# A change to a kernel

A Trainium2 kernel in raw Bass. Each change is traced through the code before it is run; then its result is given, and at the end why.

## The inputs

From the reference program:

~~~python
D_MODEL = 2048
BATCH = 1
SEQ = 256
DEPTH = 1
DEC_BATCH = 8
DEC_SEQ = 8
PAST_LEN = 2048
PAGE_SIZE = 128
N_META = 16
CHUNK = 128
M_HEADS = 4
M_DK = 256
M_DV = 256
M_WIDTH = M_HEADS * M_DV
C_WIDTH = 1024
CONV_W = 3
D_FF = 4 * D_MODEL
EPS = 1e-6
D_IN = 2 * M_HEADS * M_DK + 2 * M_WIDTH + 2 * M_HEADS + 3 * C_WIDTH + 2 * D_MODEL
kernel_name = 'hybrid_mlstm_shortconv_decode_step'
_drawn_inputs = setup_inputs
def setup_inputs(seed: int = 0) -> dict:
    key = jax.random.key(seed)
    ks = jax.random.split(key, 20)
    nrm = lambda kk, shape, scale: jax.random.normal(kk, shape, jnp.float32) * scale
    f_off = 2 * M_HEADS * M_DK + M_WIDTH + M_HEADS
    b_in = nrm(ks[0], (DEPTH, D_IN), 0.02)
    b_in = b_in.at[:, f_off:f_off + M_HEADS].add(jnp.linspace(3.0, 6.0, M_HEADS))
    return {
        'x_prompt': nrm(ks[1], (BATCH, SEQ, D_MODEL), 1.0),
        'x_sample': nrm(ks[2], (DEC_BATCH, DEC_SEQ, D_MODEL), 1.0),
        'state_mlstm_C': nrm(ks[3], (DEPTH, DEC_BATCH, M_HEADS, M_DK, M_DV), 0.5),
        'state_mlstm_n': nrm(ks[4], (DEPTH, DEC_BATCH, M_HEADS, M_DK), 0.5),
        'state_mlstm_m': nrm(ks[5], (DEPTH, DEC_BATCH, M_HEADS), 1.0),
        'state_conv': nrm(ks[6], (DEPTH, DEC_BATCH, CONV_W - 1, C_WIDTH), 1.0),
        'meta_tokens': nrm(ks[7], (N_META, D_MODEL), 1.0),
        'g_mix': 1.0 + nrm(ks[8], (DEPTH, D_MODEL), 0.02),
        'w_in': nrm(ks[9], (DEPTH, D_MODEL, D_IN), D_MODEL ** -0.5),
        'b_in': b_in,
        'w_conv': nrm(ks[10], (DEPTH, CONV_W, C_WIDTH), CONV_W ** -0.5),
        'p_a': nrm(ks[11], (DEPTH, M_WIDTH, D_MODEL), M_WIDTH ** -0.5),
        'p_b': nrm(ks[12], (DEPTH, C_WIDTH, D_MODEL), C_WIDTH ** -0.5),
        'w_o': nrm(ks[13], (DEPTH, D_MODEL, D_MODEL), D_MODEL ** -0.5),
        'g_ffn': 1.0 + nrm(ks[14], (DEPTH, D_MODEL), 0.02),
        'w_up': nrm(ks[15], (DEPTH, D_MODEL, D_FF), D_MODEL ** -0.5),
        'w_down': nrm(ks[16], (DEPTH, D_FF, D_MODEL), D_FF ** -0.5),
        'g_final': 1.0 + nrm(ks[17], (D_MODEL,), 0.02),
    }
def setup_inputs(seed=0):
    import zlib
    import numpy as np
    out = dict(_drawn_inputs(seed))
    spreads = {}
    factors = {'g_ffn': 3.676, 'g_final': 2.826}
    for name, (base, spread) in spreads.items():
        noise = np.random.default_rng([zlib.crc32(name.encode()), seed]).standard_normal(out[name].shape)
        drawn = base * np.exp(spread * noise) if base else spread * noise
        out[name] = __import__('jax').numpy.asarray(drawn.astype(out[name].dtype))
    for name, factor in factors.items():
        out[name] = (out[name] * factor).astype(out[name].dtype)
    return out
~~~

## The kernel

This version passes the check below. Parts that the changes do not touch are left out, as marked.

~~~python
from contextlib import ExitStack
import concourse.bass as bass
from concourse import mybir
F32 = mybir.dt.float32
F32R = mybir.dt.float32r
ALU = mybir.AluOpType
ACT = mybir.ActivationFunctionType
P = 128
ds = bass.ds
EPS = 1e-6
BIG = 1e30
FAR = 3e38
RING = 4
LEAD = 3
UK = 4
GC = 256
GB = GC // P
WPITCH = GC + 16
def build(nc, x_prompt, x_sample, state_C, state_n, state_m, state_conv, meta, g_mix, w_in, b_in,
# ... lines 20 to 22 left out
    _, SEQ, D = x_prompt.shape
    NB, DS, _ = x_sample.shape
    _, _, H, DK, DV = state_C.shape
    NMETA = meta.shape[0]
    CW = w_conv.shape[2]
    TAPS = w_conv.shape[1]
    FF = w_up.shape[2]
    T0 = NMETA
    TP = NMETA + SEQ
    TS = NB * DS
    T = TP + TS
    TO = T - T0
    KB = D // P
# ... lines 36 to 60 left out
    NU = D // (P * UK)
    NMG = D // GC
    NCH = FF // D
# ... lines 64 to 66 left out
    U_MERGE = U_HEAD + UH * H
# ... lines 68 to 76 left out
    TZ, ZP = T - TZ0, TP - TZ0
# ... lines 78 to 80 left out
    G_WO = G_MERGE + 4 * NMG
    G_FF = G_WO + NMG
    with ExitStack() as ctx:
        def sem(name):
            return ctx.enter_context(nc.semaphore(name))
        def tile(stack, name, shape, dt=F32):
            return stack.enter_context(nc.sbuf_tensor(name, shape, dt))
# ... lines 88 to 90 left out
        xT = tile(ctx, "x_T", [P, KB, TO])
# ... lines 92 to 94 left out
        ones = tile(ctx, "ones", [P, P])
        rbc = tile(ctx, "r_bc", [P, T])
        biasT = tile(ctx, "bias_T", [P, NB1 + NB2])
        vecT = tile(ctx, "vec_T", [P, 3 * KB + TAPS * CW // P])
        VG, VF, VL, VC = 0, KB, 2 * KB, 3 * KB
        tmp = tile(ctx, "tmp", [P, GB, T])
        spart = tile(ctx, "sum_sq_halves", [P, 2, 3])
        ssum = tile(ctx, "mean_sq_cols", [P, 3])
        rcol = tile(ctx, "r_cols", [P, 3])
        rtmp = tile(ctx, "r_tmp", [P, 3])
# ... lines 105 to 107 left out
        sqacc = tile(ctx, "sq_acc", [P, GB, TO])
# ... lines 109 to 127 left out
        with ExitStack() as st:
# ... lines 129 to 146 left out
            m0 = tile(st, "m0_row", [H, NB])
# ... lines 148 to 188 left out
        with ExitStack() as st:
            mgh = tile(st, "merged_high", [P, KB, T], F32R)
# ... lines 191 to 196 left out
            mgl = tile(st, "merged_low", [P, KB, T], F32R)
        sga, sgb = tmp[:, :, 0:TO], sqacc[:]
        hT = sqacc
        with ExitStack() as st:
            uh = tile(st, "u_high", [P, KB, T], F32R)
            ul = tile(st, "u_low", [P, KB, T], F32R)
            yo = tile(st, "y_out", [P, 3, D])
            ur = tile(st, "u_relu", [P, GB, TO])
            uq = tile(st, "u_squared", [P, GB, TO])
        ps = ctx.enter_context(nc.psum_tensor("ps", [P, 8, 512], F32))
        ACC = [ps[:, 0:2, :], ps[:, 2:4, :], ps[:, 6:8, :]]
        M = [ps[:, 4 + n, :] for n in range(4)]
        HEAD_ACC = [0, 1, 0, 1, 2]
        XBANKS = [ps[:, 4:6, :], ps[:, 6:8, :]]
        XQ, VQ = 4, 2
# ... lines 212 to 218 stand in the diff
        squares = yb[:].rearrange("p k t -> p (k t)")
        landed = [sem(f"raw_landed{s}") for s in range(RING)]
        high_done = sem("high_done")
        low_done = sem("low_done")
        unit_used = sem("unit_used")
        evacuated = sem("evacuated")
# ... lines 225 to 320 left out
        s_r2p = sem("r2_product")
        s_r2 = sem("r2_step")
        s_r2a = sem("r2_root")
        s_uq = sem("u_sq_ready")
        s_uh = sem("u_high_ready")
# ... lines 326 to 343 stand in the diff
        block = ctx.enter_context(nc.Block())
        def three_times(tail):
            return tail.rearrange("p (g t) -> p g t", t=SG).unsqueeze(2).to_broadcast([tail.shape[0], 2, 3, SG])
        def q_blocks(col):
            return qm[:].rearrange("p g (b c) -> p g b c", c=QS)[:, :, :, col:col + DS]
        @block.sync
        def _(sp):
            def first_tokens(half):
                c = slice(2 * P * half, 2 * P * (half + 1))
                in0, in1, in2 = (s_xhalf, s_xtok)[half][0:3]
                sp.dma_start(xtok[NMETA:P, 0, c], x_prompt[0, 0:P - NMETA, c]).then_inc(in0, 16)
                sp.dma_start(xtok[NMETA:NMETA + TS, 2, c],
                             x_sample.rearrange("b t d -> (b t) d")[:, c]).then_inc(in2, 16)
                sp.dma_start(xtok[0:NMETA, 0, c], meta[:, c]).then_inc(in0, 16)
            def first_weights(half):
                k = slice(UH2 * half, UH2 * (half + 1))
                sp.dma_start(raw[:, 0, k], win[:, 0, k, CU:CU + GC]).then_inc((s_whalf, landed[0])[half], 16)
            def tokens(quarter):
                c = slice(D // XQ * quarter, D // XQ * (quarter + 1))
                in0, in1, in2 = s_xtok[3 * quarter:3 * quarter + 3]
                sp.dma_start(xtok[0:NMETA, 0, c], meta[:, c]).then_inc(in0, 16)
                sp.dma_start(xtok[NMETA:P, 0, c], x_prompt[0, 0:P - NMETA, c]).then_inc(in0, 16)
                sp.dma_start(xtok[:, 1, c], x_prompt[0, P - NMETA:2 * P - NMETA, c]).then_inc(in1, 16)
                sp.dma_start(xtok[0:NMETA, 2, c], x_prompt[0, SEQ - NMETA:SEQ, c]).then_inc(in2, 16)
                sp.dma_start(xtok[NMETA:NMETA + TS, 2, c],
                             x_sample.rearrange("b t d -> (b t) d")[:, c]).then_inc(in2, 16)
            def stream(base, s, w, part, col):
                sp.wait_ge(low_done, base + s + 1)
# ... lines 372 to 380 left out
            def small():
                sp.dma_start(brows[0:NB1, :], b_in[0, 0:CG].rearrange("(k p) -> k p", p=P)).then_inc(s_brows, 16)
                sp.dma_start(brows[NB1:, :], b_in[0, CO:].rearrange("(k p) -> k p", p=P)).then_inc(s_brows, 16)
                sp.dma_start(crows[:], state_conv[0].rearrange("b r c -> (b r) c")).then_inc(s_brows, 16)
                sp.dma_start(nrows[:], state_n[0].rearrange("b h d -> (b h) d")).then_inc(s_brows, 16)
# ... lines 386 to 400 left out
            with sp.Fori(0, H) as h:
                for p, (g, u) in enumerate(zip(ORDER, PART)):
                    if g != G_C:
                        stream(U_HEAD + UH * h, p, win, u, (CQ, CK, CV, CB, CO)[g] + GC * h)
                    else:
                        b0, d = NB // 2 * (u // GB), u % GB
                        sp.wait_ge(low_done, U_HEAD + UH * h + p + 1)
                        sp.dma_start(raw[:, p % RING], state_C[0, b0:b0 + NB // 2, ds(h, 1), P * d:P * d + P, :]
                                     .rearrange("b o p e -> p (b o) e")).then_inc(landed[p % RING], 16)
                    if p == 2 * NU:
                        sp.wait_ge(s_out, 16 + 48 * h)
                        sp.dma_start(nin[:], state_n[0, :, ds(h, 1), :].rearrange("b o d -> b (o d)")) \
                            .then_inc(s_nin, 16)
                    if 2 * NU <= p < 3 * NU:
                        b0, d = NB // 2 * (u // GB), u % GB
                        if u == 0:
                            sp.wait_ge(s_rowc, 1)
                            sp.wait_ge(s_outC, 16 + 32 * h)
                        sp.dma_start(Cs[:, b0:b0 + NB // 2, d, :],
                                     state_C[0, b0:b0 + NB // 2, ds(h, 1), P * d:P * d + P, :]
                                     .rearrange("b o p e -> p (b o) e")).then_inc(s_Cin, 16)
            with sp.Fori(1, NMG + 1) as j1:
                first = U_MERGE - 3 * NU + 3 * NU * j1
                for g, col in enumerate((CGA, CGB)):
                    for u in range(NU):
                        stream(first, 4 * g + u, win, u, GC * j1 + (col - GC))
                for g, w in enumerate((wpa, wpb)):
                    for u in range(MW // (P * UK)):
                        stream(first, 8 + 2 * g + u, w, u, GC * j1 + (-GC))
            with sp.Fori(0, NMG) as j:
                for u in range(NU):
                    stream(U_WO + 4 * j, u, wwo, u, GC * j)
            with sp.Fori(0, NCH) as c:
                with sp.Fori(0, NMG) as j:
                    for u in range(NU):
                        stream(U_FF + UCH * c + 4 * j, u, wup, u, D * c + GC * j)
                with sp.Fori(0, NMG) as j:
                    for u in range(NU):
                        stream(U_FF + UCH * c + 4 * NMG + 4 * j, u, wdn, NU * c + u, GC * j)
# ... lines 440 to 446 stand in the diff
            sp.wait_ge(s_outC, 16 + 32 * H)
            sp.wait_ge(s_mout, 32)
            sp.wait_ge(s_cout, 32)
        @block.gpsimd
        def _(pool):
# ... lines 452 to 454 left out
            def gates():
                pool.dma_start(gw[:], w_in[0, :, CG:CG + 32].rearrange("(k p) n -> p k n", p=P)).then_inc(s_gw, 16)
                with nc.allow_non_contiguous_dma(reason="40 numbers"):
                    pool.dma_start(bi[:], b_in[0, CG:CG + H].rearrange("(h o) -> h o", o=1)).then_inc(s_small, 16)
                    pool.dma_start(bf[:], b_in[0, CG + H:CO].rearrange("(h o) -> h o", o=1)).then_inc(s_small, 16)
                    pool.dma_start(m0[:], state_m[0].rearrange("b h -> h b")).then_inc(s_small, 16)
# ... lines 461 to 464 left out
            const(g.memset(ones[:], 1.0))
# ... lines 466 to 510 left out
            pool.wait_ge(s_xT, KB // 4)
# ... lines 512 to 524 left out
            g.tensor_tensor(vst[:, :, DV:DV + 1].rearrange("p g o -> p (g o)"), part_of[:, 0:1].to_broadcast([SK, 2]),
                            part_of[:, 2:3].to_broadcast([SK, 2]), ALU.add).then_inc(s_qmz, 1)
# ... lines 527 to 542 left out
        def _(act):
# ... lines 544 to 577 left out
            def x_high(k0, k1):
                for k in range(k0, k1):
                    act.wait_ge(s_xtr, k // 2 + 1)
                    a.activation(xh[:, k, :], XBANKS[k // 2 % 2][:, k % 2, 0:T], ACT.Copy,
                                 scale=vecT[:, VG + k:VG + k + 1]).then_inc(s_xh, 1)
# ... lines 583 to 666 left out
            with act.Fori(0, H) as h:
# ... lines 668 to 678 left out
                for p in range(UH):
# ... lines 680 to 699 left out
                    if p == 9:
# ... lines 701 to 703 left out
                        for n in range(2):
                            a.activation(kwh[:, n, :], M[0][:, DK * n:DK * n + DK], ACT.Copy,
                                         scale=wkcol[:, n, ds(h, 1)])
                        for n in range(2):
                            ins = a.activation(kst[:, n, :], M[1][0:SK, DK * n:DK * n + DK], ACT.Copy,
                                               scale=wklow[:, n, ds(h, 1)])
# ... lines 710 to 721 left out
                    if p == 13:
# ... lines 723 to 725 left out
                        a.activation(vst[:, :, 0:DV], M[1][0:SK, :].rearrange("p (n e) -> p n e", n=2), ACT.Copy,
                                     scale=part_of[:, 1:2]).then_inc(s_vt, 1)
# ... lines 728 to 757 left out
            def high(k):
# ... lines 759 to 764 left out
                a.activation(hah[:, 2 * k:2 * k + 2, T0:T], ha[:, 2 * k:2 * k + 2, :], ACT.Copy).then_inc(s_hyh, 1)
                a.activation(ybh[:, 2 * k:2 * k + 2, T0:T], yb[:, 2 * k:2 * k + 2, :], ACT.Copy).then_inc(s_hyh, 1)
# ... lines 767 to 771 left out
            def merge(j, extra=()):
                for p in range(12):
# ... lines 774 to 776 left out
                    for pos, g, gate, done, col in ((3, 0, sga, s_sga, BGA), (7, 1, sgb, s_sgb, BGB)):
                        if p == pos:
                            act.wait_ge(evacuated, 2 + G_MERGE + 4 * j + g + 1)
# ... lines 780 to 783 left out
                    if p == 11:
# ... lines 785 to 787 left out
                        a.activation(mgh[:, ds(GB * j, GB), T0:T], sga, ACT.Copy).then_inc(s_mgh, 1)
# ... lines 789 to 792 left out
            with act.Fori(0, NMG // 2) as jj:
                for pair in range(2):
# ... lines 795 to 797 left out
                    act.wait_ge(evacuated, 2 + G_WO + j + 1)
                    act.wait_ge(s_acc, j + 1)
                    a.activation(tmp[:, :, 0:TO], xT[:, ds(GB * j, GB), :], ACT.Square).then_inc(s_x1q, 1)
                    for b in range(GB):
                        ins = a.activation(xh[:, ds(GB * j + b, 1), T0:T], xT[:, ds(GB * j + b, 1), :], ACT.Copy,
                                           scale=vecT[:, ds(VF + GB * j + b, 1)])
                    ins.then_inc(s_x1h, 1)
            a.activation(spart[:, 0], ssum[:], ACT.Sqrt).then_inc(s_tab, 1)
            def root():
                act.wait_ge(s_r2, 2)
                a.activation(rbc[:, 0:TO], tmp[:, 0, 0:TO], ACT.Sqrt).then_inc(s_r2a, 1)
            def ffn(c, first=False, last=False):
                def up(jj, extra=()):
                    for pair in range(2):
# ... lines 812 to 817 left out
                        a.activation(uh[:, ds(GB * j, GB), T0:T], uq[:], ACT.Copy).then_inc(s_uh, 1)
                if first:
                    up(0, {1: root})
                with act.Fori(1 if first else 0, NMG // 2) as jj:
                    up(jj)
                def down(jj, tail):
                    for pair in range(2):
# ... lines 825 to 827 left out
                        if last and not (tail and pair == 1):
                            j = 2 * jj + pair
                            act.wait_ge(evacuated, 2 + G_FF + 2 * NMG * c + NMG + j + 1)
                            act.wait_ge(s_ac2, j + 1)
                            a.activation(tmp[:, :, 0:TO], xT[:, ds(GB * j, GB), :], ACT.Square).then_inc(s_x2q, 1)
                            act.wait_ge(s_x2q, j + 1)
                            for b in range(GB):
                                x2 = xT[:, ds(GB * j + b, 1), :]
                                a.activation(x2, x2, ACT.Copy, scale=vecT[:, ds(VL + GB * j + b, 1)]).then_inc(s_gx, 1)
                with act.Fori(0, NMG // 2 - 1 if last else NMG // 2) as jj:
                    down(jj, False)
                if last:
                    down(NMG // 2 - 1, True)
            ffn(0, first=True)
            with act.Fori(1, NCH - 1) as c:
                ffn(c)
            ffn(NCH - 1, last=True)
# ... lines 845 to 866 stand in the diff
            dve.sem_inc(low_done, RING)
            dve.sem_inc(evacuated, 2)
            for s in (s_ha, s_s, s_cst, s_den, s_cv, s_mgl, s_mgs, s_uq, s_ul, s_nso, s_z, s_yb):
                dve.sem_inc(s, 1)
            v.memset(squart[:], 1.0).then_inc(s_set, 1)
            dve.wait_ge(s_colT, 1)
            v.tensor_copy(vecT[:, 0:KB], ACC[0][:, 0, 0:KB]).then_inc(s_col, 1)
            def split(base, s, w0=T0):
# ... lines 875 to 880 left out
            def root_step(r, x, t, seen, n):
                v.tensor_tensor(t, r, r, ALU.mult).then_inc(seen, 1)
                dve.wait_ge(seen, n + 1)
                v.tensor_tensor(t, t, x, ALU.mult).then_inc(seen, 1)
                dve.wait_ge(seen, n + 2)
                v.tensor_scalar(t, t, -0.5, 1.5, ALU.mult, ALU.add).then_inc(seen, 1)
                dve.wait_ge(seen, n + 3)
                v.tensor_tensor(r, r, t, ALU.mult).then_inc(seen, 1)
                dve.wait_ge(seen, n + 4)
# ... lines 890 to 894 left out
            def x_plain(quarter):
                for k in range(XB * quarter, XB * (quarter + 1), 2):
                    v.tensor_copy(xT[:, k:k + 2, :], XBANKS[k // 2 % 2][:, :, T0:T]).then_inc(s_xT, 1)
            def first_split(half):
                dve.wait_ge((s_half_h, high_done)[half], 1)
                dve.wait_ge((s_whalf, landed[0])[half], 16)
                k = slice(UH2 * half, UH2 * (half + 1))
                v.tensor_tensor(wl[:, 0, k, TZ0:TZ0 + GC], raw[:, 0, k], wh[:, 0, k, TZ0:TZ0 + GC].bitcast(F32),
                                ALU.subtract).then_inc((s_half_l, low_done)[half], 1)
# ... lines 904 to 911 left out
            def sum_squares(quarter):
                c = slice(D // XQ * quarter, D // XQ * (quarter + 1))
                for n, nt in enumerate((P, P, NMETA + TS)):
# ... lines 915 to 919 left out
                    v.scalar_tensor_tensor(squares[0:nt, D // XQ:2 * (D // XQ)], x, 1.0, x, ALU.mult, ALU.mult,
                                           accum_out=squart[0:nt, quarter, n:n + 1]).then_inc(s_sqd, 1)
            def mean_squares():
                dve.wait_ge(s_sq, 3 * (XQ - 1))
                dve.wait_ge(s_sqd, 3)
                v.tensor_tensor(squart[:, 0:2], squart[:, 0:2], squart[:, 2:4], ALU.add).then_inc(s_ms, 1)
                dve.wait_ge(s_ms, 1)
                v.tensor_tensor(ssum[:], squart[:, 0], squart[:, 1], ALU.add).then_inc(s_ms, 1)
                dve.wait_ge(s_ms, 2)
                v.tensor_scalar(ssum[:], ssum[:], 1.0 / D, EPS, ALU.mult, ALU.add).then_inc(s_ms, 1)
            def roots():
                dve.wait_ge(s_ms, 3)
                dve.wait_ge(s_rt, 1)
                v.reciprocal(rcol[:], rcol[:]).then_inc(s_rc, 1)
# ... lines 934 to 952 left out
            scale = rbc[:, 0:T].unsqueeze(1).to_broadcast([P, GB, T])
            scale_z = rbc[:, TZ0:T].unsqueeze(1).to_broadcast([P, GB, TZ])
            scale_o = rbc[:, T0:T].unsqueeze(1).to_broadcast([P, GB, TO])
            def evacuate_conv(i, g, p):
# ... lines 957 to 962 left out
                v.tensor_tensor(tmp[:, :, 0:TZ], ACC[g][:, :, 0:TZ], scale_z, ALU.mult).then_inc(evacuated, 1)
# ... lines 964 to 1208 left out
            def merge(j, extra=()):
                def evacuate_gate(g, gate):
                    dve.wait_ge(unit_used, RING + U_MERGE + 3 * NU * j + 4 * g + 4)
                    v.tensor_tensor(gate, ACC[g][:, :, 0:TO], scale_o, ALU.mult).then_inc(evacuated, 1)
                for p in range(12):
# ... lines 1214 to 1223 left out
                    if p == 9:
                        dve.wait_ge(s_sga, j + 1)
                        dve.wait_ge(unit_used, RING + U_MERGE + 3 * NU * j + 10)
                        v.tensor_tensor(sga, ACC[0][:, :, 0:TO], sga, ALU.mult).then_inc(evacuated, 1)
                    if p == 11:
                        dve.wait_ge(s_sgb, j + 1)
                        dve.wait_ge(unit_used, RING + U_MERGE + 3 * NU * j + 12)
                        v.tensor_tensor(sgb, ACC[1][:, :, 0:TO], sgb, ALU.mult).then_inc(evacuated, 1)
                        dve.wait_ge(evacuated, 2 + G_MERGE + 4 * j + 4)
                        dve.wait_ge(s_hyl, 8)
                        v.tensor_tensor(sga, sga, sgb, ALU.add).then_inc(s_mgs, 2)
# ... lines 1235 to 1240 left out
            v.memset(sqacc[:], 0.0).then_inc(s_acc, 1)
            with dve.Fori(0, NMG // 2) as jj:
                for pair in range(2):
# ... lines 1244 to 1247 left out
                    dve.wait_ge(s_xT, KB // 2)
                    x1 = xT[:, ds(GB * j, GB), :]
                    v.tensor_tensor(x1, ACC[pair][:, :, 0:TO], x1, ALU.add).then_inc(evacuated, 1)
                    dve.wait_ge(s_x1q, j + 1)
                    dve.wait_ge(s_acc, j + 1)
                    v.tensor_tensor(sqacc[:], sqacc[:], tmp[:, :, 0:TO], ALU.add).then_inc(s_acc, 1)
# ... lines 1254 to 1261 left out
            v.tensor_tensor(sqacc[:, 0, :], sqacc[:, 0, :], sqacc[:, 1, :], ALU.add).then_inc(s_r2, 1)
            scale_u = rbc[:, 0:TO].unsqueeze(1).to_broadcast([P, GB, TO])
            def root():
                dve.wait_ge(s_r2p, 1)
                v.tensor_scalar(tmp[:, 0, 0:TO], M[0][:, 0:TO], 1.0 / D, EPS, ALU.mult, ALU.add).then_inc(s_r2, 1)
                dve.wait_ge(s_r2a, 1)
                v.reciprocal(rbc[:, 0:TO], rbc[:, 0:TO]).then_inc(s_r2, 1)
                dve.wait_ge(s_r2, 3)
                root_step(rbc[:, 0:TO], tmp[:, 0, 0:TO], tmp[:, 1, 0:TO], s_r2, 3)
            def ffn(c, first=False, last=False):
                def up(jj, extra=()):
                    for pair in range(2):
# ... lines 1274 to 1280 left out
                        v.scalar_tensor_tensor(ur[:], ACC[pair][:, :, 0:TO], 0.0, scale_u, ALU.max, ALU.mult) \
                            .then_inc(evacuated, 1)
                        dve.wait_ge(evacuated, 2 + G_FF + 2 * NMG * c + j + 1)
# ... lines 1284 to 1287 left out
                        v.tensor_tensor(ul[:, ds(GB * j, GB), T0:T], uq[:], uh[:, ds(GB * j, GB), T0:T].bitcast(F32),
                                        ALU.subtract).then_inc(s_ul, 1)
                if first:
                    up(0, {1: root})
                with dve.Fori(1 if first else 0, NMG // 2) as jj:
                    up(jj)
                def down(jj, tail):
                    for pair in range(2):
# ... lines 1296 to 1300 left out
                        if tail and pair == 1:
                            dve.wait_ge(s_ac2, NMG)
                            v.tensor_tensor(sqacc[:, 0, :], sqacc[:, 0, :], sqacc[:, 1, :], ALU.add).then_inc(s_ac2, 1)
                        if not (tail and pair == 1):
                            dve.wait_ge(unit_used, RING + base + 4 * pair + 4)
# ... lines 1306 to 1321 stand in the diff
                            dve.wait_ge(s_x2q, j + 1)
                            dve.wait_ge(s_ac2, j + 1)
                            v.tensor_tensor(sqacc[:], sqacc[:], tmp[:, :, 0:TO], ALU.add).then_inc(s_ac2, 1)
                with dve.Fori(0, NMG // 2 - 1 if last else NMG // 2) as jj:
                    down(jj, False)
                if last:
                    down(NMG // 2 - 1, True)
            ffn(0, first=True)
            with dve.Fori(1, NCH - 1) as c:
# ... lines 1331 to 1352 stand in the diff
                return pe.matmul(out, lhsT, rhs, start=start, stop=stop)
            pe.sem_inc(unit_used, RING)
            for s in (s_bcp, s_num, s_cup):
                pe.sem_inc(s, 1)
            pe.wait_ge(s_const, 2)
            nv, nb, nc2 = vrows.shape[0], brows.shape[0], crows.shape[0]
            for n in range(WARM):
                pe.transpose(ACC[1][:, 0, 0:P], ident[:], ident[:])
            pe.wait_ge(s_gmix, 16)
            pe.transpose(ACC[0][:, 0, 0:KB], vrows[0:KB, :], ident[0:KB, 0:KB]).then_inc(s_colT, 1)
            def tokens(k):
# ... lines 1364 to 1368 left out
                for b in range(2):
                    for n, nt in enumerate((P, P, NMETA + TS)):
                        c0 = P * (2 * k + b)
                        ins = pe.transpose(XBANKS[k % 2][:, b, P * n:P * n + nt], xtok[0:nt, n, c0:c0 + P],
                                           ident[0:nt, 0:nt])
                ins.then_inc(s_xtr, 1)
            def columns():
                pe.wait_ge(s_brows, 64)
                pe.wait_ge(s_vrows, 48)
                pe.wait_ge(s_xl, KB)
                pe.wait_ge(s_xT, KB // 2)
# ... lines 1380 to 1388 left out
            def scales():
                pe.wait_ge(s_rd, 3)
                pe.wait_ge(s_const, 3)
                for n, nt in enumerate((P, P, NMETA + TS)):
                    ins = product(M[1][:, P * n:P * n + nt], ones[0:nt, :], rdiag[0:nt, n, 0:nt])
                ins.then_inc(s_rm, 1)
            def gates():
                pe.wait_ge(s_ghl, 4)
                for k in range(KB):
# ... lines 1398 to 1410 stand in the diff
                pe.wait_ge(low_done, RING + base + s + 1)
                blocks(s, acc, rh, rl, kb, c0, first, last).then_inc(unit_used, 1)
            def convolution(i):
                for p in range(UCV):
                    if p % 4 == 0:
                        pe.wait_ge(evacuated, 2 * i + p // 4 + 1)
                    unit(UCV * i, p, ACC[p // 4][:, :, 0:TZ], xh, xl, UK * (p % 4), TZ0, p % 4 == 0, p % 4 == 3)
            def first_unit():
                acc = ACC[0][:, :, 0:TZ]
                c = [slice(TZ0 + P * b, TZ0 + P * b + P) for b in range(GB)]
                for half in range(2):
                    ks = range(UH2 * half, UH2 * (half + 1))
                    pe.wait_ge(s_xh, UH2 * (half + 1))
                    pe.wait_ge((s_half_h, high_done)[half], 1)
                    for b in range(GB):
                        for k in ks:
                            product(acc[:, b, :], wh[:, 0, k, c[b]], xh[:, k, TZ0:T], k == 0, False)
                    pe.wait_ge(s_xl, UH2 * (half + 1))
                    for b in range(GB):
                        for k in ks:
                            product(acc[:, b, :], wh[:, 0, k, c[b]], xl[:, k, TZ0:T], False, False)
                    if half == 0:
# ... lines 1433 to 1439 left out
            def first(p):
# ... lines 1441 to 1483 left out
            with pe.Fori(0, H) as h:
                for p in range(UH):
# ... lines 1486 to 1497 left out
                    else:
                        n, c0 = (T, 0) if g in (1, 2) else (TO, T0)
                        if u == 0:
                            pe.wait_ge(evacuated, G_HEAD + GH * h + g + 1)
# ... lines 1502 to 1529 left out
                    if p == 18:
# ... lines 1531 to 1534 left out
                        for e in range(GB):
                            out, c = M[e], slice(P * e, P * e + P)
                            pe.matmul(out[:, 0:NQ0], vth[:, 0, c], Eh[:], start=True, stop=False, skip_group_check=True)
                            pe.matmul(out[:, 0:NQ0], vth[:, 0, c], El[:], start=False, stop=False,
                                      skip_group_check=True)
                            pe.matmul(out[:, 0:NQ0], vtl[:, 0, c], Eh[:], start=False, stop=False,
                                      skip_group_check=True)
# ... lines 1542 to 1545 left out
                            pe.matmul(out[:, TP - T0:TO], cq[:, c], fold[:], start=False, stop=True,
                                      skip_group_check=True)
# ... lines 1548 to 1588 left out
            def merge(j, extra=()):
                for g in range(4):
                    pe.wait_ge(evacuated, G_MERGE + 4 * j + g + 1)
                    acc = ACC[g % 2][:, :, 0:TO]
# ... lines 1593 to 1595 left out
                    else:
                        pe.wait_ge(s_hyl, 8)
                        rh, rl = ((hah, hal), (ybh, ybl))[g - 2]
# ... lines 1599 to 1605 left out
            with pe.Fori(0, NMG // 2) as jj:
                for pair in range(2):
                    pe.wait_ge(evacuated, G_WO + 2 * jj + pair + 1)
                    for u in range(NU):
                        pe.wait_ge(s_mgl, 1 + 2 * u + 2)
                        unit(U_WO + 8 * jj, 4 * pair + u, ACC[pair][:, :, 0:TO], mgh, mgl, UK * u, T0,
                             u == 0, u == NU - 1)
            def up(c, jj, extra=()):
                for pair in range(2):
                    pe.wait_ge(evacuated, G_FF + 2 * NMG * c + 2 * jj + pair + 1)
                    for u in range(NU):
                        pe.wait_ge(s_x1l, 2 * u + 2)
                        unit(U_FF + UCH * c + 8 * jj, 4 * pair + u, ACC[pair][:, :, 0:TO], xh, xl, UK * u, T0,
# ... lines 1619 to 1621 left out
            def down(c, jj, extra=()):
                for pair in range(2):
                    pe.wait_ge(evacuated, G_FF + 2 * NMG * c + NMG + 2 * jj + pair + 1)
                    for u in range(NU):
                        pe.wait_ge(s_ul, 1 + NMG * c + 2 * u + 2)
                        unit(U_FF + UCH * c + 4 * NMG + 8 * jj, 4 * pair + u, ACC[pair][:, :, 0:TO], uh, ul,
                             UK * u, T0, u == 0, u == NU - 1)
                        if NU * pair + u in extra:
                            extra[NU * pair + u]()
            def rms_product():
                pe.wait_ge(s_r2, 1)
                product(M[0][:, 0:TO], ones[:], sqacc[:, 0, :]).then_inc(s_r2p, 1)
            def by_tokens(parts):
# ... lines 1635 to 1663 stand in the diff
            with pe.Fori(0, NMG // 2) as jj:
                down(0, jj)
            with pe.Fori(1, NCH - 1) as c:
                with pe.Fori(0, NMG // 2) as jj:
                    up(c, jj)
                with pe.Fori(0, NMG // 2) as jj:
                    down(c, jj)
            with pe.Fori(0, NMG // 2) as jj:
                up(NCH - 1, jj)
# ... lines 1673 to 1690 stand in the diff
    import numpy as np
    import concourse.bacc as bacc
    from concourse.bass_utils import run_bass_kernel_spmd
    nc = bacc.Bacc("TRN2", target_bir_lowering=False, num_devices=1)
    arrays, args = {}, []
# ... lines 1696 to 1699 left out
    L, NB, H, DK, DV = inputs["state_mlstm_C"].shape
# ... lines 1701 to 1704 left out
    for i, shape in enumerate(shapes):
# ... lines 1706 to 1709 left out
~~~

## The check

Each version is built for the chip and then run in the instruction-level simulator with its race detector on. The run must end, and the outputs must be finite and agree with the reference within bounds. A version can fail by a data race, a semaphore race, a deadlock, NaN or inf, wrong values, a read of memory that it has not written, or a refusal by the build. The simulator fills memory that was never written with NaN and refuses most reads of bytes that still belong to an earlier tile.

## Change 1, to the kernel above

~~~diff
--- before.py
+++ after.py
@@ -212,7 +212,9 @@
         XB = KB // XQ
         UH2 = UK // 2
         assert XQ == NU and XB == UK
-        YPARTS = [(0, 0), (0, 1), (0, 2), (1, 0), (1, 1), (1, 2), (2, 0), (2, 1), (2, 2), (0, 3), (1, 3), (2, 3)]
+        YPARTS = [(0, 0), (0, 1), (0, 2), (0, 3)] + [(n, q) for q in range(4) for n in (1, 2)]
+        YHALF = [slice(0, P), slice(P, TO)]
+        YCOLS = [slice(0, 1), slice(1, 3)]
         YBANK = [5, 6, 7, 0, 1, 2, 3]
         NCONST = 27
         WARM, MID = 13, 3
@@ -326,18 +328,18 @@
         s_ul = sem("u_low_ready")
         s_x2 = sem("x2_ready")
         s_x2q = sem("x2_sq_ready")
-        s_x2b = sem("x2_last_block_ready")
+        s_x2h = sem("x2_last_tokens_ready")
         s_ac2 = sem("sq_acc2_step")
         s_r3p = sem("r3_product")
         s_r3 = sem("r3_step")
         s_r3a = sem("r3_root")
         s_tab = sem("root_table_loaded")
         s_yt = sem("y_transposed")
-        s_y = sem("y_ready")
+        s_yd = sem("y_ready_dve")
         s_yout = sem("y_stored")
-        s_lastb = sem("last_blocks_done")
+        s_lasth = sem("last_tokens_done")
         s_gx = sem("x2_times_g_ready")
-        s_yodd = sem("y_odd_ready")
+        s_ya = sem("y_ready_act")
         def cut(w):
             return w[0].rearrange("(u k p) n -> p u k n", k=UK, p=P)
         win, wpa, wpb, wwo, wup, wdn = (cut(w) for w in (w_in, p_a, p_b, w_o, w_up, w_down))
@@ -440,7 +442,7 @@
             for i, (n, q) in enumerate(YPARTS):
                 c = slice(512 * q, 512 * q + 512)
                 dst = y_prompt[0, P * n:P * n + P, c] if n < 2 else y_sample.rearrange("b t d -> (b t) d")[:, c]
-                sp.wait_ge((s_y, s_yodd)[i % 2], i // 2 + 1)
+                sp.wait_ge((s_ya, s_yd)[i % 2], i // 2 + 1)
                 sp.dma_start(dst, yo[0:P if n < 2 else TS, n, c]).then_inc(s_yout, 16)
             sp.wait_ge(s_yout, 16 * len(YPARTS))
             sp.wait_ge(s_out, 16 + 48 * H)
@@ -845,22 +847,33 @@
             act.wait_ge(s_tab, 1)
             a.activation(spart[:, 0], ssum[:], ACT.Sqrt).then_inc(s_tab, 1)
             act.wait_ge(s_ac2, NMG)
-            for b in range(GB):
-                act.wait_ge(s_x2b, b + 1)
-                a.activation(tmp[:, b, 0:TO], xT[:, KB - GB + b, :], ACT.Square).then_inc(s_x2q, 1)
-            act.wait_ge(s_r3, 1)
-            a.activation(rcol[:], ssum[:], ACT.Sqrt).then_inc(s_r3a, 1)
-            act.wait_ge(s_x2q, NMG + 1)
-            act.wait_ge(s_gx, KB - 1)
-            a.activation(xT[:, KB - 1, :], xT[:, KB - 1, :], ACT.Copy, scale=vecT[:, VL + KB - 1:VL + KB]) \
-             .then_inc(s_gx, 1)
-            act.wait_ge(s_r3, 6)
-            for i, (n, q) in enumerate(YPARTS):
-                if i % 2 == 1:
-                    nt = P if n < 2 else TS
-                    act.wait_ge(s_yt, i + 1)
-                    a.activation(yo[0:nt, n, 512 * q:512 * q + 512], ps[0:nt, YBANK[i % len(YBANK)], :], ACT.Copy,
-                                 scale=rcol[0:nt, n:n + 1]).then_inc(s_yodd, 1)
+            def square_last(half):
+                act.wait_ge(s_x2h, 2 * half + 1)
+                a.activation(tmp[:, :, YHALF[half]], xT[:, KB - GB:KB, YHALF[half]], ACT.Square).then_inc(s_x2q, 1)
+            def root_of(half):
+                act.wait_ge(s_r3, 6 * half + 1)
+                a.activation(rcol[:, YCOLS[half]], ssum[:, YCOLS[half]], ACT.Sqrt).then_inc(s_r3a, 1)
+            def times_g(half):
+                act.wait_ge(s_x2q, NMG + half)
+                x2 = xT[:, KB - 1, YHALF[half]]
+                a.activation(x2, x2, ACT.Copy, scale=vecT[:, VL + KB - 1:VL + KB]).then_inc(s_gx, 1)
+            def out(i):
+                n, q = YPARTS[i]
+                nt = P if n < 2 else TS
+                act.wait_ge(s_r3, 6 if n == 0 else 12)
+                act.wait_ge(s_yt, i + 1)
+                a.activation(yo[0:nt, n, 512 * q:512 * q + 512], ps[0:nt, YBANK[i % len(YBANK)], :], ACT.Copy,
+                             scale=rcol[0:nt, n:n + 1]).then_inc(s_ya, 1)
+            square_last(0)
+            times_g(0)
+            root_of(0)
+            out(0)
+            square_last(1)
+            times_g(1)
+            out(2)
+            root_of(1)
+            for i in range(4, len(YPARTS), 2):
+                out(i)
         @block.vector
         def _(dve):
             v = nc.vector
@@ -1306,16 +1319,6 @@
                         dve.wait_ge(evacuated, 2 + G_FF + 2 * NMG * c)
                         x2 = xT[:, ds(GB * j, GB), :]
                         if tail and pair == 1:
-                            for b in range(GB):
-                                k = KB - GB + b
-                                dve.wait_ge(s_lastb, b + 1)
-                                v.tensor_tensor(xT[:, k, :], ACC[pair][:, b, 0:TO], xT[:, k, :],
-                                                ALU.add).then_inc(s_x2b, 1)
-                                if b == 0:
-                                    dve.wait_ge(s_x2q, NMG)
-                                    dve.wait_ge(s_ac2, NMG + 1)
-                                    v.tensor_tensor(sqacc[:, 0, :], sqacc[:, 0, :], tmp[:, 0, 0:TO],
-                                                    ALU.add).then_inc(s_ac2, 1)
                             continue
                         v.tensor_tensor(x2, ACC[pair][:, :, 0:TO], x2, ALU.add).then_inc(evacuated, 1)
                         if last:
@@ -1331,22 +1334,46 @@
                 ffn(c)
             v.memset(sqacc[:], 0.0).then_inc(s_ac2, 1)
             ffn(NCH - 1, last=True)
-            dve.wait_ge(s_gx, KB - GB)
-            v.tensor_scalar(xT[:, KB - GB, :], xT[:, KB - GB, :], vecT[:, VL + KB - GB:VL + KB - GB + 1], None,
-                            ALU.mult).then_inc(s_gx, 1)
-            dve.wait_ge(s_r3p, 1)
-            dve.wait_ge(s_tab, 2)
-            v.tensor_scalar(ssum[:], M[0][:, 0:3], 1.0 / D, EPS, ALU.mult, ALU.add).then_inc(s_r3, 1)
-            dve.wait_ge(s_r3a, 1)
-            v.reciprocal(rcol[:], rcol[:]).then_inc(s_r3, 1)
-            dve.wait_ge(s_r3, 2)
-            root_step(rcol[:], ssum[:], rtmp[:], s_r3, 2)
-            for i, (n, q) in enumerate(YPARTS):
-                if i % 2 == 0:
-                    nt = P if n < 2 else TS
-                    dve.wait_ge(s_yt, i + 1)
-                    v.tensor_scalar(yo[0:nt, n, 512 * q:512 * q + 512], ps[0:nt, YBANK[i % len(YBANK)], :],
-                                    rcol[0:nt, n:n + 1], None, ALU.mult).then_inc(s_y, 1)
+            def x2_last(half, acc):
+                dve.wait_ge(s_lasth, 2 - acc)
+                x2 = xT[:, KB - GB:KB, YHALF[half]]
+                v.tensor_tensor(x2, ACC[acc][:, :, YHALF[half]], x2, ALU.add).then_inc(s_x2h, 1)
+            def times_g(half):
+                dve.wait_ge(s_x2q, NMG + half)
+                x2 = xT[:, KB - GB, YHALF[half]]
+                v.tensor_scalar(x2, x2, vecT[:, VL + KB - GB:VL + KB - GB + 1], None, ALU.mult).then_inc(s_gx, 1)
+            def scale_last(half):
+                c = YCOLS[half]
+                dve.wait_ge(s_r3p, half + 1)
+                dve.wait_ge(s_tab, 2)
+                v.tensor_scalar(ssum[:, c], M[0][:, c], 1.0 / D, EPS, ALU.mult, ALU.add).then_inc(s_r3, 1)
+                dve.wait_ge(s_r3a, half + 1)
+                v.reciprocal(rcol[:, c], rcol[:, c]).then_inc(s_r3, 1)
+                dve.wait_ge(s_r3, 6 * half + 2)
+                root_step(rcol[:, c], ssum[:, c], rtmp[:, c], s_r3, 6 * half + 2)
+            def out(i):
+                n, q = YPARTS[i]
+                nt = P if n < 2 else TS
+                dve.wait_ge(s_yt, i + 1)
+                v.tensor_scalar(yo[0:nt, n, 512 * q:512 * q + 512], ps[0:nt, YBANK[i % len(YBANK)], :],
+                                rcol[0:nt, n:n + 1], None, ALU.mult).then_inc(s_yd, 1)
+            x2_last(0, 1)
+            for b in range(GB):
+                dve.wait_ge(s_x2q, NMG)
+                dve.wait_ge(s_ac2, NMG + 1 + b)
+                v.tensor_tensor(sqacc[:, 0, YHALF[0]], sqacc[:, 0, YHALF[0]], tmp[:, b, YHALF[0]],
+                                ALU.add).then_inc(s_ac2, 1)
+            times_g(0)
+            x2_last(1, 1)
+            scale_last(0)
+            dve.wait_ge(s_x2h, 2)
+            x2_last(1, 0)
+            out(1)
+            times_g(1)
+            out(3)
+            scale_last(1)
+            for i in range(5, len(YPARTS), 2):
+                out(i)
         @block.tensor
         def _(pe):
             def product(out, lhsT, rhs, start=True, stop=True):
@@ -1398,13 +1425,14 @@
                     product(M[3][:, 0:T], gws[:, k, :], xh[:, k, :], start=k == 0, stop=False)
                     ins = product(M[3][:, 0:T], gws[:, k, :], xl[:, k, :], start=False, stop=k == KB - 1)
                 ins.then_inc(s_gp, 1)
-            def blocks(s, acc, rh, rl, kb, c0, first, last, ks=range(UK), bs=range(GB)):
+            def blocks(s, acc, rh, rl, kb, c0, first, last, t0=0):
                 w, n = s % RING, acc.shape[2]
-                for b in bs:
+                m0 = c0 + t0
+                for b in range(GB):
                     for i, (wt, mt) in enumerate(((wh, rh), (wh, rl), (wl, rh))):
-                        for k in ks:
+                        for k in range(UK):
                             c = c0 + P * b
-                            ins = product(acc[:, b, :], wt[:, w, k, c:c + P], mt[:, kb + k, c0:c0 + n],
+                            ins = product(acc[:, b, :], wt[:, w, k, c:c + P], mt[:, kb + k, m0:m0 + n],
                                           start=first and i == 0 and k == 0, stop=last and i == 2 and k == UK - 1)
                 return ins
             def unit(base, s, acc, rh, rl, kb, c0, first, last):
@@ -1635,29 +1663,40 @@
                 for i in parts:
                     n, q = YPARTS[i]
                     nt = P if n < 2 else TS
-                    pe.wait_ge(s_gx, 4 * q + 4)
+                    pe.wait_ge(s_gx, 4 * q + 4 + (GB if n > 0 and q == 3 else 0))
                     if YBANK[i % len(YBANK)] in (2, 3):
-                        pe.wait_ge(s_x2b, GB)
+                        pe.wait_ge(s_x2h, 2)
+                    if YBANK[i % len(YBANK)] in (0, 1):
+                        pe.wait_ge(s_x2h, 3)
                     if i >= len(YBANK):
                         old = i - len(YBANK)
-                        pe.wait_ge((s_y, s_yodd)[old % 2], old // 2 + 1)
+                        pe.wait_ge((s_ya, s_yd)[old % 2], old // 2 + 1)
                     for k in range(4):
                         ins = pe.transpose(ps[0:nt, YBANK[i % len(YBANK)], P * k:P * k + P],
                                            xT[:, 4 * q + k, P * n:P * n + nt], ident[:])
                     ins.then_inc(s_yt, 1)
+            def first_sums():
+                pe.wait_ge(s_ac2, NMG + 1 + GB)
+                pe.matmul(M[0][:, 0:1], sqacc[:, 0, 0:P], ones[:, 0:1], start=True, stop=True).then_inc(s_r3p, 1)
             def last_group():
                 c, jj = NCH - 1, NMG // 2 - 1
                 for pair in range(2):
                     pe.wait_ge(evacuated, G_FF + 2 * NMG * c + NMG + 2 * jj + pair + 1)
-                    for u in range(NU - pair):
+                    for u in range(NU - 2 * pair):
                         pe.wait_ge(s_ul, 1 + NMG * c + 2 * u + 2)
                         unit(U_FF + UCH * c + 4 * NMG + 8 * jj, 4 * pair + u, ACC[pair][:, :, 0:TO], uh, ul,
                              UK * u, T0, u == 0, u == NU - 1)
                 pe.wait_ge(s_ul, 1 + NMG * c + 2 * NU)
                 pe.wait_ge(low_done, RING + U_FF + UCH * c + 4 * NMG + 8 * jj + 8)
-                for b in range(GB):
-                    blocks(7, ACC[1][:, :, 0:TO], uh, ul, UK * (NU - 1), T0, False, True,
-                           bs=(b,)).then_inc(s_lastb, 1)
+                for half, c in enumerate(YHALF):
+                    if half == 1:
+                        pe.wait_ge(evacuated, G_FF + 2 * NMG * NCH + 1)
+                    for u in (NU - 2, NU - 1):
+                        if half == 1 and u == NU - 1:
+                            first_sums()
+                        ins = blocks(4 + u, ACC[1 - half][:, :, c], uh, ul, UK * u, T0,
+                                     half == 1 and u == NU - 2, u == NU - 1, c.start)
+                    ins.then_inc(s_lasth, 1)
             up(0, 0, {1: rms_product})
             with pe.Fori(1, NMG // 2) as jj:
                 up(0, jj)
@@ -1673,18 +1712,20 @@
             with pe.Fori(0, NMG // 2 - 1) as jj:
                 down(NCH - 1, jj)
             last_group()
-            pe.wait_ge(s_ac2, NMG + 2)
+            by_tokens(range(0, 2))
             both = sqacc[:].rearrange("p b t -> p (b t)")
-            for n in range(3):
-                pe.matmul(M[0][:, n:n + 1], both[:, P * n:P * n + P], ones[:, 0:1], start=n == 0, stop=False,
+            pe.wait_ge(s_r3, 1)
+            for n in (1, 2):
+                pe.matmul(M[0][:, n:n + 1], both[:, P * n:P * n + P], ones[:, 0:1], start=n == 1, stop=False,
                           skip_group_check=True)
-            by_tokens(range(0, 1))
+            by_tokens(range(2, 3))
             pe.wait_ge(s_x2q, NMG + 1)
-            for n, nt in enumerate((P, P, TS)):
-                ins = pe.matmul(M[0][0:nt, n:n + 1], tmp[:, 1, P * n:P * n + nt], ones[:, 0:1], start=False,
-                                stop=n == 2, skip_group_check=True)
+            for n, nt in ((1, P), (2, TS)):
+                for b in range(GB):
+                    ins = pe.matmul(M[0][0:nt, n:n + 1], tmp[:, b, P * n:P * n + nt], ones[:, 0:1], start=False,
+                                    stop=n == 2 and b == 1, skip_group_check=True)
             ins.then_inc(s_r3p, 1)
-            by_tokens(range(1, len(YPARTS)))
+            by_tokens(range(3, len(YPARTS)))
 _INS = ["x_prompt", "x_sample", "state_mlstm_C", "state_mlstm_n", "state_mlstm_m", "state_conv", "meta_tokens",
         "g_mix", "w_in", "b_in", "w_conv", "p_a", "p_b", "w_o", "g_ffn", "w_up", "w_down", "g_final"]
 def kernel(**inputs):
~~~

### Trace

1. The hunks, in order.
   - YPARTS is reordered: i=0..3 are (0,0)..(0,3), then (1,q),(2,q) for q=0..3. YHALF is 0:128 and 128:320; YCOLS is 0:1 and 1:3.
   - Semaphores are renamed: s_x2b to s_x2h, s_lastb to s_lasth, s_y/s_yodd to s_yd/s_ya.
   - SP waits s_ya for even i and s_yd for odd i.
   - ScalarE's tail becomes square_last, times_g, root_of and out, by token half.
   - VectorE's last-pair block goes; x2_last, times_g, scale_last and out follow ffn.
   - `blocks` loses `ks`/`bs` and gains `t0`.
   - TensorE's by_tokens, first_sums, last_group and final sums change. Banks: ACC[0]=0,1; ACC[1]=2,3; M[0]=4; outputs use 5,6,7,0,1,2,3.

2. Sizes: T0=16, TO=320, KB=16, NMG=8, NCH=4, NU=4. Does the token split cover everything? `m0 = c0 + t0` gives moving columns 16:144 for half 0 and 144:336 for half 1. T=336, so both are inside. Weight columns still use c0+128b. All 320 tokens are covered.

3. Is the last product complete? Pair 1 runs `range(NU - 2 * pair)`, so u=0,1 over 320 columns of ACC[1]. Half 0 then adds u=2,3 to columns 0:128 there. Half 1 puts u=2,3 for columns 128:320 into ACC[0], with start at u=2. VectorE adds `x2_last(1, 1)` (units 0,1) and `x2_last(1, 0)` (units 2,3). `blocks(4 + u, ...)` takes slots 6%4=2 and 7%4=3, as unit would. All four units are counted once per token.

4. Is ACC[0] free for half 1? PE waits evacuated ≥ G_FF+2·8·4+1 = G_FF+65. The last pair 0 has group index G_FF+62, and its evacuation makes 2+G_FF+62+1 = G_FF+65. The start flag hits only after that read. The units now without `unit_used` increments are the last two. Ring slots of four make units 4..7 depend on 0..3, which still increment. The staging lines are left out, but no printed wait needs the missing count.

5. Does half 0 in ACC[1] accumulate properly? u=0,1 set the bits over 320 columns, and the start=False products to 0:128 add. Per the Trainium skill's PSUM page, last_mm has no effect on hardware, so columns 128:320 keep their partial sums and a synchronised read of them is allowed. A group check exists (`skip_group_check=True` appears elsewhere). Here the stop covers a sub-range of the started columns, without that flag. Whether the check works by bank or by exact range is not printed; this stays a risk.

6. Bank conflicts: VectorE reads banks 2,3 while PE writes banks 0,1, then 4, 5 and 6. x2_last(1,0) waits s_lasth ≥ 2, after the last write to banks 0,1. by_tokens waits s_x2h ≥ 2 for banks 2,3 and ≥ 3 for banks 0,1. i=3 (bank 0), 4 (bank 1), 5 (bank 2) and 6 (bank 3) are so guarded. Reuses i=7..11 wait old=0..4: s_ya 1, s_yd 1, s_ya 2, s_yd 2, s_ya 3. Each matches its reader.

7. s_x2q: seven earlier squares, then 8 and 9. VectorE's adds wait 8, times_g waits 8 and 9, and PE waits 9. s_ac2: memset 1, seven adds reach 8, the fold makes 9, and the two half-0 adds make 10 and 11. Their waits are 9 and 10. first_sums waits 8+1+2=11. All agree.

8. M[0]: first_sums starts and stops column 0. PE waits s_r3 ≥ 1 before the start on column 1, so VectorE has read column 0. That start clears the bank's bits, not data; column 2 then overwrites and later products add. tmp holds squares for both b after s_x2q 9. Column 2 in partitions 64:128 carries finite, positive sums from sqacc b=1, and only 64 rows are used. Sound.

9. s_r3 per half: 1 scale, 2 reciprocal, 3..6 root_step; then 7, 8, 9..12. root_of waits 1 and 7, root_step starts from 2 and 8, ScalarE's out waits 6 or 12. VectorE's out follows root_step's closing wait n+4. s_r3a 1, 2 and s_r3p 1, 2 fit. s_tab ≥ 2 still protects ssum.

10. s_gx is now incremented by ScalarE and VectorE without the old waits 14 and 15. Can PE's wait 16 be met by the wrong pair? Earlier increments make 14, and both half-0 products make 16. ScalarE's second needs s_x2q 9, hence s_x2h 3, hence x2_last(1,0), which VectorE queues after its times_g(0). VectorE's second also needs s_x2q 9, queued on ScalarE after its first. The Trainium skill's PSUM page calls both queues strict FIFO, with engine-attached updates at completion. No wait sits at 15 or 17; n>0, q=3 waits 18. No substitute increment reaches 16.

11. Data in xT: x2_last(1,1) writes 128:320 after s_x2q 8, so square_last(0) is over; ScalarE's times_g(0) touches 0:128, disjoint. `dve.wait_ge(s_x2h, 2)` orders the two half-1 adds. The earlier `evacuated` wait before `continue` remains, covering prior chunks' writes to those blocks. tmp is rewritten only after s_ac2 ≥ 8.

12. Is there a cycle? PE: half 0, half 1 with u=2, first_sums (needs VectorE's adds, which need s_lasth 1), u=3, transposes 0,1, s_r3 1, sums, transpose 2, s_x2q 9. VectorE: scale_last(0) needs s_r3p 1 and ScalarE's root_of(0), then x2_last(1,0) needs s_lasth 2, and out(1) needs s_yt 2. ScalarE: out(0) needs s_yt 1, square_last(1) needs s_x2h 3, out(2) needs s_yt 3. VectorE's out(3) needs s_yt 4, which PE gives after s_x2q 9 and s_gx 16. Then s_r3p 2 is already in. All progress.

13. The operands are ordinary: GpSimd is not involved, in-place ops have one PSUM input, slices are aligned. Whether a left-out line still passes `ks=` to `blocks` is not visible; `unit` does not.

14. Forecast: a pass. The riskiest new access is x2_last(1,1)'s read of columns 128:320 of a group stopped only over 0:128; s_lasth ≥ 1 orders it after units 0 and 1. The remaining doubts are the group check and the shared s_gx.

Verdict before the run: it passes the check (chance of passing: 77 in 100).

### Result

The version passed the check. It also gave the right result on a Trainium2 chip.

## Why change 1 passed

A near version failed with a data race:

~~~text
PsumBankConflict: PSUM bank conflict (core 0): DVE READ(ps) and the earlier PE WRITE(ps) both use PSUM bank 2, partitions 0-31, and nothing orders them: the earlier instruction is PE instruction #12389 and engine DVE is only synchronized with PE instructions through #12385.
Prior Instruction I-8889 :  PE Matmult out=[dt.float32@ps_set+1152:[[4096, 128], [1, 192]]] in=[dt.float32r@u_high_set+3840:[[5376, 128], [1, 192]], dt.float32r@w_split_set+3008:[[8704, 128], [1, 128]]] start_tensor_calc=False stop_tensor_calc=False tile_size=(128, 128) tile_position=(0, 0) 
[cut]
~~~

From that version to this one (the hunks that bear on the fault; 2 others are left out):

~~~diff
--- before.py
+++ after.py
@@ -1335,8 +1335,8 @@
             v.memset(sqacc[:], 0.0).then_inc(s_ac2, 1)
             ffn(NCH - 1, last=True)
-            def x2_last(half):
-                dve.wait_ge(s_lasth, half + 1)
+            def x2_last(half, acc):
+                dve.wait_ge(s_lasth, 2 - acc)
                 x2 = xT[:, KB - GB:KB, YHALF[half]]
-                v.tensor_tensor(x2, ACC[1][:, :, YHALF[half]], x2, ALU.add).then_inc(s_x2h, 1)
+                v.tensor_tensor(x2, ACC[acc][:, :, YHALF[half]], x2, ALU.add).then_inc(s_x2h, 1)
             def times_g(half):
                 dve.wait_ge(s_x2q, NMG + half)
@@ -1365,6 +1365,8 @@
                                 ALU.add).then_inc(s_ac2, 1)
             times_g(0)
+            x2_last(1, 1)
             scale_last(0)
-            x2_last(1)
+            dve.wait_ge(s_x2h, 2)
+            x2_last(1, 0)
             out(1)
             times_g(1)
@@ -1665,4 +1667,6 @@
                     if YBANK[i % len(YBANK)] in (2, 3):
                         pe.wait_ge(s_x2h, 2)
+                    if YBANK[i % len(YBANK)] in (0, 1):
+                        pe.wait_ge(s_x2h, 3)
                     if i >= len(YBANK):
                         old = i - len(YBANK)
@@ -1686,8 +1690,11 @@
                 pe.wait_ge(low_done, RING + U_FF + UCH * c + 4 * NMG + 8 * jj + 8)
                 for half, c in enumerate(YHALF):
+                    if half == 1:
+                        pe.wait_ge(evacuated, G_FF + 2 * NMG * NCH + 1)
                     for u in (NU - 2, NU - 1):
                         if half == 1 and u == NU - 1:
                             first_sums()
-                        ins = blocks(4 + u, ACC[1][:, :, c], uh, ul, UK * u, T0, False, half == 1 and u == NU - 1, c.start)
+                        ins = blocks(4 + u, ACC[1 - half][:, :, c], uh, ul, UK * u, T0,
+                                     half == 1 and u == NU - 2, u == NU - 1, c.start)
                     ins.then_inc(s_lasth, 1)
             up(0, 0, {1: rms_product})
~~~

The place most easily broken is VectorE reading ACC[1] (banks 2 and 3) while TensorE goes on with the second token half. In this version half 1 goes elsewhere: `blocks(4 + u, ACC[1 - half][:, :, c], ...)` puts it in ACC[0] (banks 0 and 1), with start at `half == 1 and u == NU - 2`. `pe.wait_ge(evacuated, G_FF + 2 * NMG * NCH + 1)` holds that start until pair 0 has been evacuated. VectorE adds both pieces: `x2_last(1, 1)` for units 0 and 1, `x2_last(1, 0)` for units 2 and 3. TensorE returns to banks 2 and 3 only after `s_x2h` reaches 2, and to banks 0 and 1 after 3.

The near version kept half 1 in `ACC[1][:, :, c]`. Its message names a PE matmul of 192 columns from u_high, the half-1 width, writing bank 2, and a DVE read of bank 2 that only waited for #12385. That read is likely `x2_last(0)`, released by the first `s_lasth` increment while half-1 products followed into the same bank. Disjoint columns do not help: the Trainium skill's PSUM page says that two engines on one bank and quadrant collide even there.

The trace in hindsight. The forecast was right. Steps 4 and 6 decided it: half 1 goes into banks 0 and 1 after the evacuation wait, and the later transposes wait `s_x2h` 2 and 3. Recounts agree: G_FF+65, `s_ac2` 11, `s_gx` 16 and 18, `s_r3` 6 and 12.

Step 8 holds for column 2 too: the flattened slice 256:384 takes the last 64 columns of block 0, then the first 64 of block 1, and those of block 1 give output partitions 64:128. It is right that only 64 rows are used.

Step 5 left the group check open, and step 13 a left-out `ks=` caller; the clean build and run settle both for this kernel. Step 4 rested partly on left-out staging lines.

To carry over. When an accumulation is split by columns so that one part is read early, check that the matmuls still to come write another PSUM bank than the one being read or wait for that read, and that each bank's next write waits for its last reader.
